# A change to a kernel

A Trainium2 kernel in raw Bass. Each change is traced through the code before it is run; then its result is given, and at the end why.

## The inputs

From the reference program:

~~~python
D_MODEL = 1024
BATCH = 1
SEQ = 256
DEPTH = 1
N_MIXERS = 4
EPS = 1e-6
CONV_WIDTH = 31
HGRN_EXPAND = 128
HGRN_HEADS = D_MODEL // HGRN_EXPAND
HGRN_CHUNK = 64
POOL_WINDOWS = (2, 4, 8, 16)
POOL_GROUPS = len(POOL_WINDOWS)
POOL_DIM = D_MODEL // POOL_GROUPS
SB_HEADS = 16
SB_HEAD_DIM = D_MODEL // SB_HEADS
SB_BLOCK = 128
MOE_GROUPS = 4
MOE_EXPERTS_PER_GROUP = 8
MOE_EXPERTS = MOE_GROUPS * MOE_EXPERTS_PER_GROUP
MOE_TOP_K = 2
MOE_HIDDEN = D_MODEL // 2
MOE_BLOCK = 128
DEPTH_2 = 2
N_A = DEPTH_2 // 2
N_B = DEPTH_2 - N_A
H_A = 16
NOPE_A = 64
ROPE_A = 32
V_A = 64
Q_LORA = 768
KV_LORA = 256
WIDTH_A = H_A * V_A
QBLOCK = 128
H_B = 16
HD_B = 64
WIDTH_B = H_B * HD_B
MOBA_BLOCK = 256
MOBA_TOPK = 3
QCHUNK = 8
THETA = 10000.0
LN_EPS = 1e-5
RMS_EPS = 1e-6
ALPHA = (2 * DEPTH_2) ** 0.25
BETA = (8 * DEPTH_2) ** (-0.25)
_drawn_inputs = setup_inputs
def setup_inputs(seed=0):
    out = dict(first_inputs(seed))
    for name, value in second_inputs(seed + 1).items():
        if name != "x":
            out[name + "_2"] = value
    return out
def setup_inputs(seed=0):
    import zlib
    import numpy as np
    out = dict(_drawn_inputs(seed))
    spreads = {}
    factors = {'ada_b': 3.007,
     'norm_mix_g': 5.403,
     'conv_b_in': 8.0,
     'conv_b_dw': 7.356,
     'conv_ln_g': 4.909,
     'conv_ln_b': 6.692,
     'moe_b_rg': 8.0,
     'moe_b_re': 8.0,
     'mla_q_norm_2': 8.0,
     'mla_kv_norm_2': 8.0}
    for name, (base, spread) in spreads.items():
        noise = np.random.default_rng([zlib.crc32(name.encode()), seed]).standard_normal(out[name].shape)
        drawn = base * np.exp(spread * noise) if base else spread * noise
        out[name] = __import__('jax').numpy.asarray(drawn.astype(out[name].dtype))
    for name, factor in factors.items():
        out[name] = (out[name] * factor).astype(out[name].dtype)
    return out
~~~

## The kernel

This version passes the check below. Parts that the changes do not touch are left out, as marked.

~~~python
from contextlib import ExitStack
import numpy as np
import concourse.bass as bass
from concourse import mybir
ALU = mybir.AluOpType
ACT = mybir.ActivationFunctionType
F32 = mybir.dt.float32
I32 = mybir.dt.int32
AX = mybir.AxisListType
P = 128
T = 256
NT = T // P
D = 1024
KD = D // P
TAPS = 31
EXPERTS = 32
# ... lines 17 to 21 left out
SLOTS_A = 2 * T
# ... lines 23 to 30 left out
NOPE, ROPE = 64, 32
QK = NOPE + ROPE
HD = 64
# ... lines 34 to 36 left out
SCALE_B = HD ** -0.5
SLOT = 4096
RING = 9
RING_C = 7
# ... lines 41 to 47 stand in the diff
GATES_AT = 13
C_IDENT, C_ONES = 0, P
R_STRICT, R_IOTA = 0, P
R_IOTA32 = R_IOTA
R_IOTA2 = P + SLOTS_A
R_COLS = 2 * P + SLOTS_A
# ... lines 54 to 59 left out
COL = {}
_at = 0
for _name, _n in VECTORS:
    COL[_name] = _at
    _at += _n
PAR = _at
def two_blocks(nc, A, out):
    with ExitStack() as ctx:
        def sb(name, shape, dt=F32):
            return ctx.enter_context(nc.sbuf_tensor(name, shape, dt))
        sems = {}
        def sem(name):
            if name not in sems:
                sems[name] = ctx.enter_context(nc.semaphore(name))
            return sems[name]
        R0 = RING * SLOT
        R = R0 + KD * T
        arena = sb("arena", [P, R + 13312])
        consts = sb("consts", [P, 2 * P])
        par = sb("par", [P, PAR])
        mod = sb("mod", [P, 48])
# ... lines 81 to 83 left out
        ps = [ctx.enter_context(nc.psum_tensor(f"bank{i}", [P, 512], F32)) for i in range(8)]
        def area(off, k, n):
            return arena[:, off:off + k * n].rearrange("p (k n) -> p k n", k=k)
        ident = consts[:, C_IDENT:C_IDENT + P]
        ones = consts[:, C_ONES:C_ONES + P]
        def col(name, j=0):
            return par[:, COL[name] + j:COL[name] + j + 1]
        a1, a2 = der[:, 8:16], der[:, 16:24]
        own = der[:, 28:40].rearrange("p (b q) -> p b q", b=BODY)
        eps6, eps5 = der[:, 24:25], der[:, 25:26]
        xT = area(R0, KD, T)
        sq = area(R + 2048, KD, T)
        h = area(R + 4096, KD, T)
# ... lines 97 to 112 stand in the diff
        xw = [area(R + 4608 + b * KD * WIN, KD, WIN) for b in range(BODY)]
        weighted = [area(R + 6144 + b * NT * P, NT, P) for b in range(BODY)]
        silu_g = arena[0:WIN, R + 6912:R + 6912 + HIDDEN]
        hid = arena[0:WIN, R + 7424:R + 7424 + HIDDEN]
        turned_e = [arena[:, R + 10240 + b * 512:R + 10752 + b * 512] for b in range(BODY)]
# ... lines 118 to 142 left out
        stats = area(R + 12312, NT, 20)
        def slot(s, k=KD, n=512):
            return arena[:, s * SLOT:s * SLOT + k * n].rearrange("p (k n) -> p k n", k=k)
        use, fills, reads = {}, [0] * 8, [0] * 8
        def plan(name, b, readers=1, counted=1):
# ... lines 148 to 169 stand in the diff
            for half in range(2):
                plan(("h2tok", t, half), 2 * t + half)
        plan("rank", 4, 1)
        for j in range(KD):
            plan(("gather", j), j % 4)
# ... lines 175 to 220 left out
        def may_fill(pe, name):
            b, _, before, _ = use[name]
            if before:
                pe.wait_ge(sem(f"bank{b}_read"), before)
            return ps[b]
        def filled(eng, name):
            b, n, _, _ = use[name]
            eng.wait_ge(sem(f"bank{b}_full"), n + 1)
            return ps[b]
        def full(name):
            return sem(f"bank{use[name][0]}_full")
        def read(name):
            return sem(f"bank{use[name][0]}_read")
        def moved(eng, name):
            b, _, _, after = use[name]
            eng.wait_ge(sem(f"bank{b}_read"), after)
# ... lines 237 to 253 stand in the diff
                chunk((kind, n), s, [(whole(s), A["w_conv_out"][n])], ("proj1", 4 * n + 3))
        CHUNKS_A = len(chunks)
        assert CHUNKS_A % RING == 0
        def next_c():
            return (RING_C - 1 + len(chunks) - CHUNKS_A) % RING_C
# ... lines 259 to 272 left out
        for kind, w in (("kv", A["w_kv"]), ("in", A["w_in_b"])):
# ... lines 274 to 283 left out
        landed, place, count = {}, {}, [0] * RING
# ... lines 285 to 292 left out
        def arrived(eng, name):
            eng.wait_ge(sem(f"slot{place[name]}"), landed[name])
            return place[name]
# ... lines 296 to 303 left out
            eng.wait_ge(sem("table_ready"), 1)
            most = eng.value_load(table[0:1, EXPERTS:EXPERTS + 1], min_val=0, max_val=T)
            return most > WIN
        S_P1, S_P2, S_W1, S_W2 = 1000, 1002, 1004, 1006
# ... lines 308 to 314 stand in the diff
                    sp.dma_start(dst, src).then_inc(sem(f"slot{s}"), 16)
# ... lines 316 to 322 stand in the diff
                sp.dma_start(whole(s), src).then_inc(sem(f"slot{s}"), 16)
            for e in range(BODY):
                for m in range(3):
                    filled(sp, chunks[CHUNKS_A - RING + 3 * e + m][3])
                    load_matrix(e, e, m)
            with sp.Fori(0, LOOPS - 1) as it:
                for b in range(BODY):
                    sp.wait_ge(gu_full, it * BODY + (b + 1))
                    load_matrix(it * BODY + (BODY + b), b, 0)
                    load_matrix(it * BODY + (BODY + b), b, 1)
                    sp.wait_ge(y_full, it * BODY + (b + 1))
                    load_matrix(it * BODY + (BODY + b), b, 2)
            for b in range(PEELED):
                e = LOOPS * BODY + b
                sp.wait_ge(gu_full, e - BODY + 1)
                load_matrix(e, b, 0)
                load_matrix(e, b, 1)
                sp.wait_ge(y_full, e - BODY + 1)
                load_matrix(e, b, 2)
            with sp.If(overflow(sp)):
                sp.wait_ge(y_full, EXPERTS)
                with sp.Fori(0, EXPERTS) as e:
                    sp.wait_ge(sem("over_done"), e * 3 + 1)
# ... lines 346 to 348 left out
                sp.wait_ge(sem("over_done"), 3 * EXPERTS + 1)
            for i in range(CHUNKS_A, len(chunks)):
# ... lines 351 to 354 left out
                elif s == RING_C - 1:
                    sp.wait_ge(gu_full, LOOPS * BODY)
                elif s < 3 * PEELED:
                    e = LOOPS * BODY + s // 3
                    sp.wait_ge(gu_full if s % 3 < 2 else y_full, e + 1)
                load(i)
            sp.wait_ge(sem("turned"), 2 * KD)
# ... lines 362 to 365 left out
            for t in range(NT):
                for side, lo, hi in (("left", 0, SPLIT), ("right", SPLIT, D)):
                    sp.wait_ge(sem(f"out_{side}"), t + 1)
                    sp.dma_start(out[0, t * P:(t + 1) * P, lo:hi], x_rows[:, t, lo:hi]) \
                        .then_inc(sem("out_done"), 16)
            sp.wait_ge(sem("out_done"), 16 * 2 * NT)
        @block.gpsimd
        def _(pool):
# ... lines 374 to 381 stand in the diff
                                       ALU.mult, ALU.add).then_inc(sem("diag_ready"), 1)
                    made += 1
            pool.wait_ge(sem("diag_used"), made)
            pool.memset(y_e, 0.0).then_inc(sem("zeros_ready"), 1)
# ... lines 386 to 389 left out
            def window(e, r, b, ready):
                place = e if r == 0 else e + (4 + EXPERTS * r)
# ... lines 392 to 394 left out
                at = pool.value_load(table[0:1, bass.ds(place, 1)], min_val=0, max_val=SLOTS_A)
# ... lines 396 to 401 left out
                pool.tensor_copy(xw[b], xg[:, :, bass.ds(at, WIN)]).then_inc(ready, 1)
# ... lines 403 to 409 left out
            pool.sem_inc(sem("over_done"), 1)
# ... lines 411 to 451 left out
            for t in range(NT):
# ... lines 453 to 457 left out
                pool.tensor_tensor(x, x, affine[:, 2, SPLIT:D], ALU.mult).then_inc(sem("right_step"), 1)
                pool.wait_ge(sem("right_step"), 2 * t + 2)
                pool.tensor_tensor(x, x, affine[:, 3, SPLIT:D], ALU.add).then_inc(sem("out_right"), 1)
        @block.scalar
        def _(act):
            act.dma_start(par[:, :], A["vectors"]).then_inc(sem("par_in"), 16)
            act.dma_start(consts[:, :], A["k_base"]).then_inc(sem("consts_in"), 16)
            act.dma_start(brow[:, :], A["router_bias"]).then_inc(sem("router_in"), 16)
            def norm_std(name, n, eps):
                bank = filled(act, name)
                to = std if name in ("ms1", "var1", "ms2") else std2
                act.activation(to, bank[:, 0:T], ACT.Sqrt, bias=eps, scale=1.0 / n).then_inc(read(name), 1)
            act.wait_ge(sem("par_in"), 16)
            act.activation(cact[:, :, :], par[:, COL["c"]:COL["c"] + 8].unsqueeze(2).broadcast_to((P, KD, 32)),
                           ACT.Silu).then_inc(sem("c_ready"), 1)
# ... lines 473 to 511 stand in the diff
                    .then_inc(sem("act_ready"), 1)
            for j in range(KD):
                moved(act, ("proj1", j))
                act.activation(sq[:, j, :], xT[:, j, :], ACT.Square).then_inc(sem("squared2"), 1)
                if j == 0:
                    act.dma_start(rc, A["k_route"]).then_inc(sem("route_in"), 16)
# ... lines 518 to 523 left out
                    .then_inc(sem("h2_ready"), 1)
            for t in range(NT):
                for half in range(2):
                    name = ("h2tok", t, half)
# ... lines 528 to 533 stand in the diff
            act.activation(small[:, 88:90], small[:, 88:90], ACT.Exp).then_inc(sem("pair_exp"), 1)
            for j in range(0, KD, 2):
                bank = filled(act, ("gather", j))
                act.activation(xg[:, j, 0:SLOTS_A], bank[:, :], ACT.Copy).then_inc(read(("gather", j)), 1)
            def silu(full_sem, n, done):
                act.wait_ge(full_sem, n)
                act.activation(silu_g, GU_BANK[WIN:2 * WIN, :], ACT.Silu).then_inc(done, 1)
            def move_turned(full_sem, n, b, done):
                act.wait_ge(full_sem, n)
                act.activation(turned_e[b], T_BANK[:, :], ACT.Copy).then_inc(done, 1)
# ... lines 544 to 559 left out
            for j in range(KD):
                moved(act, ("acc", j // 2))
                act.activation(sq2[:, j, :], xT[:, j, :], ACT.Square).then_inc(sem("squared3"), 1)
            act.dma_start(ac, A["k_mla"]).then_inc(sem("mla_in"), 16)
            act.dma_start(arena[:, R + 12352:R + 12352 + KD * ROPE], A["w_rope"][0]).then_inc(sem("wrope_in"), 16)
# ... lines 565 to 596 left out
            def attention(layer):
                for i in range(HEADS + 2):
                    if i == GATES_AT:
                        for half in range(2):
                            name = ("gates", layer, half)
                            bank = filled(act, name)
                            to = gate[:, 4 + 2 * half:6 + 2 * half, :].rearrange("p j n -> p (j n)")
                            act.activation(to, bank[:, :], ACT.Silu).then_inc(read(name), 1)
                    if i < HEADS:
                        b = i % 4
                        moved(act, ("s", layer, i))
                        act.activation(prob[:, b, 0:P], prob[:, b, 0:P], ACT.Exp, bias=smin[:, b, 0:1],
                                       scale=-1.0, accum_out=ssum[:, b, 0:1]).then_inc(sem("exp_done"), 1)
                        act.activation(prob[:, b, P:3 * P], prob[:, b, P:3 * P], ACT.Exp, bias=smin[:, b, 1:2],
                                       scale=-1.0, accum_out=ssum[:, b, 1:2]).then_inc(sem("exp_done"), 1)
# ... lines 612 to 623 left out
            def turned_back(t):
                name = ("back", t, 0)
                bank = filled(act, name)
                for j in range(KD // 2):
                    act.activation(xT[:, j, t * P:(t + 1) * P], bank[:, j * P:(j + 1) * P], ACT.Identity,
                                   bias=col("ln_b_2", j), scale=col("ln_g_2", j)).then_inc(read(name), 1)
# ... lines 630 to 634 left out
            for n in range(2):
                for j in range(KD):
# ... lines 637 to 640 left out
                    act.activation(raw_b[:, j, :], bank[:, 0:T], ACT.Copy).then_inc(read(name), 1)
                for w in range(4):
                    name = ("gate", 1, w) if n else ("v2", w // 2, w % 2)
                    bank = filled(act, name)
                    if n:
                        act.activation(gate[:, w, :], bank[:, 0:T], ACT.Silu).then_inc(read(name), 1)
                    else:
                        act.activation(v[:, w // 2, (w % 2) * 512:(w % 2 + 1) * 512], bank[:, :], ACT.Copy) \
                            .then_inc(read(name), 1)
# ... lines 650 to 652 left out
        def _(pe):
            pe.sem_inc(t_full, C_T)
            pe.wait_ge(sem("consts_in"), 16)
            def total(name, src, tiles, ready):
                bank = may_fill(pe, name)
                for k in range(tiles):
                    ready(k)
                    mm = pe.matmul(bank[:, 0:T], ones, src[:, k, :], start=(k == 0), stop=(k == tiles - 1))
                mm.then_inc(full(name), 1)
            def project(name, w, lo, m, rhs, k0=0, n=T, at=0, part=0, tiles=KD, done=True, ready=None):
                bank = ps[use[name][0]]
                for k in range(tiles):
                    if ready:
                        ready(k)
                    mm = pe.matmul(bank[part:part + m, at:at + n], w[:, k, lo:lo + m], rhs[:, k0 + k, :],
# ... lines 668 to 721 stand in the diff
                    may_fill(pe, ("proj1", j))
                    project(("proj1", j), w, (j % 4) * P, P, h,
                            ready=(lambda k: pe.wait_ge(sem("act_ready"), k + 1)) if j == 0 else None)
            total("ms2", sq, KD, lambda k: pe.wait_ge(sem("squared2"), k + 1))
# ... lines 726 to 733 left out
            mm.then_inc(full("logit_rows"), 1)
            def token_major(t, half):
# ... lines 736 to 739 left out
                mm.then_inc(full(name), 1)
# ... lines 741 to 743 left out
            for t in range(NT):
                mm = pe.transpose(bank[:, t * 64:t * 64 + CHOICES], logit_rows[:, t * P:(t + 1) * P],
                                  ident[0:CHOICES, 0:CHOICES])
            mm.then_inc(full("logit"), 1)
# ... lines 748 to 758 stand in the diff
            bank = may_fill(pe, "rank")
            strict = rc[:, R_STRICT:R_STRICT + P]
            picked = small[:, 384:448].rearrange("p (t e) -> p t e", t=NT)
            pe.matmul(bank[:, 0:32], strict, picked[:, 0, :], start=True, stop=True)
            pe.matmul(bank[:, 32:64], ones, picked[:, 0, :], start=True, stop=False)
            pe.matmul(bank[:, 32:64], strict, picked[:, 1, :], start=False, stop=True)
# ... lines 765 to 770 stand in the diff
                for t in range(NT):
                    pe.wait_ge(sem("sel_ready"), t + 1)
                    moved(pe, ("h2tok", t, j // 4))
                    mm = pe.matmul(bank[:, :], h2_tok[:, t, j * P:(j + 1) * P], sel[:, t, :],
                                   start=(t == 0), stop=(t == NT - 1))
                mm.then_inc(full(name), 1)
# ... lines 777 to 793 left out
            def down(b, w):
                for f in range(KF):
                    for half in range(2):
                        mm = pe.matmul(Y_BANK[half * WIN:(half + 1) * WIN, :], hid_t[b][:, f, :],
                                       w[:, f, half * 512:(half + 1) * 512], start=(f == 0), stop=(f == KF - 1),
                                       skip_group_check=True)
# ... lines 800 to 857 left out
            for n in range(2):
                w = slot(arrived(pe, ("cq", n)))
                for j in range(4 * n, 4 * n + 4):
                    may_fill(pe, ("cq", j))
                    project(("cq", j), w, (j % 4) * P, P, xT,
                            ready=(lambda k: pe.wait_ge(sem("x_normed"), k + 1)) if j == 0 else None)
# ... lines 864 to 917 left out
            def attention(layer, q_of, k_of, ready, w):
                for i in range(HEADS + 3):
# ... lines 920 to 937 left out
                    if i >= 3:
                        n = i - 3
                        name = ("o", layer, n // 2)
                        at = HD * (n % 2)
# ... lines 942 to 996 left out
            for n, kind in enumerate(("kv", "in")):
                for j in range(KD):
# ... lines 999 to 1001 left out
                    project(("raw", n, j), w, (j % 4) * P, P, xT,
                            ready=layer_ready if n == j == 0 else None)
# ... lines 1004 to 1029 left out
        def _(dve):
            steps = [0]
            def then(ins):
                steps[0] += 1
                ins.then_inc(sem("vector_step"), 1)
                dve.wait_ge(sem("vector_step"), steps[0])
# ... lines 1036 to 1043 left out
            def rstd_of(name):
                return inverse(name, ps[use[name][0]][:, T:2 * T])
            dve.memset(eps6, EPS).then_inc(sem("eps_ready"), 1)
            dve.memset(eps5, LN_EPS).then_inc(sem("eps_ready"), 1)
# ... lines 1048 to 1116 stand in the diff
            rstd = rstd_of("var1")
# ... lines 1118 to 1123 stand in the diff
                                         in1=xT[:, j, :], op0=ALU.mult, op1=ALU.add) \
                    .then_inc(read(("proj1", j)), 1)
            rstd = rstd_of("ms2")
            for j in range(KD):
# ... lines 1128 to 1136 left out
            dve.tensor_copy(logit_rows, bank[0:CHOICES, 0:T]).then_inc(read("logit_rows"), 1)
# ... lines 1138 to 1140 left out
            dve.tensor_copy(logit, bank[:, 0:128].rearrange("p (t e) -> p t e", t=NT)[:, :, 0:CHOICES]) \
                .then_inc(read("logit"), 1)
            moved(dve, "logit")
            gmax, m1, m2, mn = small[:, 72:74], small[:, 74:76], small[:, 76:78], small[:, 78:80]
            def first_max(values, n, most, flags, cand, picked):
                then(dve.tensor_reduce(most, values, AX.X, ALU.max))
                then(dve.tensor_tensor(flags, values, wide(most, n), ALU.is_equal))
                for t in range(NT):
                    ins = dve.scalar_tensor_tensor(out=cand[:, t, :], in0=flags[:, t, :], scalar=-64.0,
                                                   in1=iota32[:, 0:n], op0=ALU.mult, op1=ALU.add)
                    if t < NT - 1:
                        ins.then_inc(sem("first_half"), 1)
                        first[0] += 1
                then(ins)
                dve.wait_ge(sem("first_half"), first[0])
                then(dve.tensor_reduce(mn, cand, AX.X, ALU.min))
                then(dve.tensor_tensor(picked, cand, wide(mn, n), ALU.is_equal))
            first = [0]
# ... lines 1159 to 1170 left out
            first_max(em, EXPERTS, m1, flags, cand, oh1)
            then(dve.scalar_tensor_tensor(out=em.rearrange("p t e -> p (t e)"),
                                          in0=oh1.rearrange("p t e -> p (t e)"), scalar=-3 * BIG,
                                          in1=em.rearrange("p t e -> p (t e)"), op0=ALU.mult, op1=ALU.add))
# ... lines 1175 to 1180 stand in the diff
            then(dve.tensor_reduce(gsum, tmp(80, NT, 4), AX.X, ALU.add))
            then(dve.reciprocal(gp, gsum))
            dve.wait_ge(sem("pair_exp"), 1)
            then(dve.tensor_scalar(es, small[:, 88:90], 1.0, None, ALU.add))
# ... lines 1185 to 1194 left out
            dve.tensor_tensor(pos, bank[:, 0:64].rearrange("p (t e) -> p t e", t=NT),
                              start.unsqueeze(1).broadcast_to((P, NT, EXPERTS)), ALU.add).then_inc(read("rank"), 1)
# ... lines 1197 to 1200 left out
            dve.tensor_reduce(small[:, S_P2:S_P2 + 2], flags, AX.X, ALU.add).then_inc(sem("slots_known"), 1)
# ... lines 1202 to 1261 left out
            rstd = rstd_of("ms3")
# ... lines 1263 to 1299 left out
            for g in range(HEADS // 4):
# ... lines 1301 to 1310 left out
                for c in range(4):
                    part = slice(ROPE * c, ROPE * (c + 1))
                    ins = dve.tensor_tensor(qh[NOPE:QK, 4 * g + c, :], q[part], turn[part], ALU.add)
                ins.then_inc(sem("q_ready"), 1)
            mask = ac[:, A_MASK:A_MASK + T]
            def attention(layer, scale):
                for i in range(HEADS + 4):
                    if i < HEADS:
# ... lines 1319 to 1323 left out
                        dve.tensor_tensor_reduce(out=prob[:, b, 0:P], in0=bank[:, 0:P], in1=mask[:, P:T],
                                                 scale=-scale, scalar=3e38, op0=ALU.add, op1=ALU.min,
                                                 accum_out=smin[:, b, 0:1]).then_inc(sem("scores_part"), 1)
                        dve.wait_ge(sem("scores_part"), HEADS * layer + i + 1)
                        dve.tensor_tensor_reduce(out=prob[:, b, P:3 * P], in0=bank[:, P:3 * P], in1=mask,
                                                 scale=-scale, scalar=3e38, op0=ALU.add, op1=ALU.min,
# ... lines 1330 to 1376 left out
            for t in range(NT):
                name = ("back", t, 1)
                bank = filled(dve, name)
                for j in range(KD // 2):
                    dve.tensor_scalar(xT[:, 4 + j, t * P:(t + 1) * P], bank[:, j * P:(j + 1) * P],
                                      col("ln_g_2", 4 + j), col("ln_b_2", 4 + j), ALU.mult, ALU.add) \
                        .then_inc(read(name), 1)
            dve.wait_ge(sem("moba_in"), 16)
            half_hd = HD // 2
            for n in range(2):
                for j in range(KD):
# ... lines 1388 to 1390 left out
                    for lo in range(0, P, half_hd):
                        to = lo + half_hd if lo % HD == 0 else lo - half_hd
                        ins = dve.tensor_tensor(turned[to:to + half_hd, j, :], bank[lo:lo + half_hd, 0:T],
                                                ac[lo:lo + half_hd, A_SIN:A_SIN + T], ALU.mult)
                        if lo < P - half_hd:
                            steps[0] += 1
                            ins.then_inc(sem("vector_step"), 1)
                    ins.then_inc(read(name), 1)
# ... lines 1399 to 1401 left out
                    to = qb if n else kb
# ... lines 1403 to 1405 left out
            out_norm(1)
def tiles(w, n):
    k = w.shape[0] // P
    return w.reshape(k, P, w.shape[1] // n, n).transpose(2, 1, 0, 3).reshape(-1, P, k * n)
# ... lines 1410 to 1422 stand in the diff
        "w_rope": tiles(mla[:, D:D + ROPE], ROPE),
        "w_gate_a": tiles(mla[:, D + ROPE:], 512),
        "w_ukv": tiles(a["mla_w_ukv_2"][0], 2048),
        "w_uq": tiles(a["mla_w_uq_2"][0], 384),
# ... lines 1427 to 1460 left out
def kernel(**inputs):
# ... lines 1462 to 1464 left out
    arrays, A = {}, {}
# ... lines 1466 to 1468 left out
    for name, a in given.items():
        arrays[f"in_{name}"] = a
        A[name] = nc.dram_tensor(f"in_{name}", a.shape, mybir.dt.from_np(a.dtype), kind="ExternalInput").ap()
# ... lines 1472 to 1475 left out
~~~

## The check

Each version is built for the chip and then run in the instruction-level simulator with its race detector on. The run must end, and the outputs must be finite and agree with the reference within bounds. A version can fail by a data race, a semaphore race, a deadlock, NaN or inf, wrong values, a read of memory that it has not written, or a refusal by the build. The simulator fills memory that was never written with NaN and refuses most reads of bytes that still belong to an earlier tile.

## Change 1, to the kernel above

~~~diff
--- before.py
+++ after.py
@@ -41,7 +41,9 @@
 BODY = 3
 LOOPS = EXPERTS // BODY
 PEELED = EXPERTS - LOOPS * BODY
-PE_TAPS = 7
+PE_TAPS = (7, 7, 7, 7, 8, 8, 8, 8)
+LAST = KD - 1
+PE_ORDER = (0, 1, 2, 3, 4, LAST, 5, 6)
 DIAGS = 8
 SPLIT = 640
 ROWS_AT = 13
@@ -97,16 +99,16 @@
         u = area(R + 6144, KD, TAPS - 1 + T)
         y = area(R + 8432, KD, T)
         sg = area(R + 10480, 4, T)
-        diag = area(R + 11504, DIAGS, P)
-        cact = area(R + 13040, KD, 32)
-        ada_rows = arena[:, R + 12528:R + 13040]
+        diag = area(R, DIAGS, P)
+        cact = area(R + 12288, KD, 32)
+        ada_rows = arena[:, R + 1024:R + 1536]
         std = arena[:, R + 6144:R + 6144 + T]
         scaled = area(R, KD, T)
         h2 = area(R + 4608, KD, T)
         h2_tok = area(R + 6656, NT, D)
         small = arena[:, R + 9216:R + 10240]
         sel = area(R + 10240, NT, SLOTS_A)
-        rc = arena[:, R + 12528:R + 12528 + R_COLS]
+        rc = arena[:, R + 12544:R + 12544 + R_COLS]
         wr = arena[:, R + 8704:R + 8704 + KD * CHOICES].rearrange("p (k n) -> p k n", k=KD)
         logit_rows = small[0:CHOICES, 640:640 + T]
         xg = area(R, KD, PADDED)
@@ -148,22 +150,26 @@
             use[name] = (b, fills[b], reads[b], reads[b] + readers)
             fills[b] += counted
             reads[b] += readers
-        plan("ms1", 7)
-        plan(("ada", 0), 6)
-        plan(("mod", 0), 5)
+        plan("ms1", 3)
+        for i in range(4):
+            plan(("ada", i), i % 2)
+            plan(("mod", i), 2)
         for j in range(KD):
             plan(("glu_a", j), 2 * (j % 2))
             plan(("glu_g", j), 2 * (j % 2) + 1)
-        for pair in range(KD // 2):
-            plan(("conv", pair), 4 + pair % 2, readers=2, counted=0)
-        for g in (1, 2):
-            plan(("ada", g), 5 + g)
-            plan(("mod", g), g - 1)
-        plan("mean1", 6, readers=0)
-        plan("var1", 7)
+        for j in range(KD):
+            plan(("conv", j), 4 + j % 4, counted=0)
+        plan("late", 0, counted=0)
+        for i, b in ((4, 1), (6, 2), (8, 3)):
+            plan(("ada", i), b)
+            plan(("mod", i), b)
+        plan("mean1", 4, readers=0)
+        plan("var1", 5)
         for j in range(KD):
             plan(("proj1", j), j % 4)
         plan("ms2", 7)
+        plan(("ada", 10), 6)
+        plan(("mod", 10), 6)
         plan("logit_rows", 4)
         plan("logit", 5)
         for t in range(NT):
@@ -237,17 +243,21 @@
         def partly_moved(eng, name, n):
             b, _, before, _ = use[name]
             eng.wait_ge(sem(f"bank{b}_read"), before + n)
+        def rows_of(i):
+            return sq[:, 0:2, :].rearrange("p j n -> p (j n)") if i == 10 else ada_rows
+        def diags_through(j):
+            return sum(PE_TAPS[c] for c in PE_ORDER[:PE_ORDER.index(j) + 1])
         def whole(s, n=SLOT):
             return arena[:, s * SLOT:s * SLOT + n]
         chunks = []
         def chunk(name, s, parts, last):
             chunks.append((name, s, parts, last))
         order = [("ada", i) for i in range(4)] + [("glu", i) for i in range(4)] \
-            + [("ada", i) for i in range(4, 12)] + [("proj1", 0), ("proj1", 1)]
+            + [("ada", i) for i in range(4, 10)] + [("proj1", 0), ("proj1", 1), ("ada", 10), ("ada", 11)]
         for i, (kind, n) in enumerate(order):
             s = i % RING
             if kind == "ada":
-                chunk((kind, n), s, [(whole(s), A["w_ada"][n])], ("ada", n // 4))
+                chunk((kind, n), s, [(whole(s), A["w_ada"][n])], ("ada", n if n < 4 else n - n % 2))
             elif kind == "glu":
                 chunk((kind, n), s, [(whole(s), A["w_glu"][n])], ("glu_g", 2 * n + 1))
             else:
@@ -308,7 +318,6 @@
         block = ctx.enter_context(nc.Block())
         @block.sync
         def _(sp):
-            sp.dma_start(arena[:, R0:R], A["x_columns"]).then_inc(sem("x_in"), 16)
             def load(i):
                 _, s, parts, _ = chunks[i]
                 for dst, src in parts:
@@ -316,7 +325,16 @@
             for i in range(CHUNKS_A):
                 if i >= RING:
                     filled(sp, chunks[i - RING][3])
-                load(i)
+                if chunks[i][0] == ("ada", 3):
+                    half = SLOT // 2
+                    s = chunks[i][1]
+                    sp.dma_start(whole(s, half), A["w_ada"][3][:, 0:half]).then_inc(sem("ada_half"), 16)
+                    sp.dma_start(arena[:, s * SLOT + half:(s + 1) * SLOT], A["w_ada"][3][:, half:SLOT]) \
+                        .then_inc(sem(f"slot{s}"), 16)
+                else:
+                    load(i)
+                if chunks[i][0] == ("ada", 1):
+                    sp.dma_start(arena[:, R0:R], A["x_columns"]).then_inc(sem("x_in"), 16)
             def load_matrix(e, b, m):
                 s = 3 * b + m
                 src = expert_w[m][bass.ds(e, 1)].rearrange("e p n -> p (e n)")
@@ -374,8 +392,8 @@
             pool.wait_ge(sem("consts_in"), 16)
             pool.wait_ge(sem("par_in"), 16)
             made = 0
-            for j in range(KD):
-                for w in range(PE_TAPS):
+            for j in PE_ORDER:
+                for w in range(PE_TAPS[j]):
                     if made >= DIAGS:
                         pool.wait_ge(sem("diag_used"), made - DIAGS + 1)
                     pool.tensor_scalar(diag[:, made % DIAGS, :], ident, col("conv_w_dw", w * KD + j), 0.0,
@@ -473,39 +491,50 @@
             act.wait_ge(sem("x_in"), 16)
             for j in range(KD):
                 act.activation(sq[:, j, :], xT[:, j, :], ACT.Square).then_inc(sem("squared0"), 1)
+            def ada_row(i, at, n):
+                bank = filled(act, ("ada", i))
+                act.activation(rows_of(i)[:, at * P:(at + n) * P], bank[:, 0:n * P], ACT.Copy) \
+                    .then_inc(read(("ada", i)), 1)
+            ada_row(0, 0, 1)
             act.wait_ge(sem("eps_ready"), 2)
             norm_std("ms1", D, eps6)
-            moved(act, ("mod", 0))
-            for j in range(KD):
-                act.wait_ge(sem("h_scaled"), j + 1)
-                act.activation(h[:, j, :], h[:, j, :], ACT.Identity, bias=mod[:, j:j + 1]) \
-                    .then_inc(sem("h_ready"), 1)
+            for i in (1, 2):
+                ada_row(i, i, 1)
+            for i in range(4):
+                if i == 3:
+                    ada_row(3, 3, 1)
+                act.wait_ge(sem("a1_ready"), i + 1)
+                act.activation(h[:, 2 * i, :], h[:, 2 * i, :], ACT.Identity, bias=mod[:, 2 * i:2 * i + 1],
+                               scale=a1[:, 2 * i:2 * i + 1]).then_inc(sem("h_even"), 1)
             def sigmoid(j):
                 bank = filled(act, ("glu_g", j))
                 if j >= 4:
                     moved(act, ("glu_a", j - 4))
                 act.activation(sg[:, j % 4, :], bank[:, 0:T], ACT.Sigmoid, bias=col("conv_b_in", KD + j)) \
                     .then_inc(read(("glu_g", j)), 1)
-            def convolved(pair):
-                act.wait_ge(sem("conv_done"), 2 * pair + 2)
-                bank = ps[use[("conv", pair)][0]]
-                for c in range(2):
-                    j = 2 * pair + c
-                    act.activation(y[:, j, :], bank[:, c * T:(c + 1) * T], ACT.Identity, bias=col("conv_b_dw", j)) \
-                        .then_inc(read(("conv", pair)), 1)
-            for j in range(5):
+            def convolved(j):
+                act.wait_ge(sem("diag_used"), diags_through(j))
+                bank = ps[use[("conv", j)][0]]
+                act.activation(y[:, j, :], bank[:, 0:T], ACT.Copy).then_inc(read(("conv", j)), 1)
+            for j in range(4):
                 sigmoid(j)
-            convolved(0)
-            sigmoid(5)
-            sigmoid(6)
-            convolved(1)
-            sigmoid(7)
-            convolved(2)
-            convolved(3)
+            for j in range(4):
+                convolved(j)
+                sigmoid(j + 4)
+            convolved(4)
+            ada_row(4, 0, 2)
+            act.wait_ge(sem("diag_used"), diags_through(LAST))
+            bank = ps[use["late"][0]]
+            act.activation(y[:, LAST, :], bank[:, 0:T], ACT.Copy).then_inc(read("late"), 1)
+            ada_row(6, 2, 2)
+            convolved(5)
+            convolved(6)
             for j in range(KD):
                 act.wait_ge(sem("centred1"), j + 1)
                 act.activation(sq[:, j, :], y[:, j, :], ACT.Square).then_inc(sem("squared1"), 1)
             norm_std("var1", D, eps6)
+            filled(act, ("mod", 4))
+            ada_row(8, 0, 2)
             for j in range(KD):
                 act.wait_ge(sem("normed1"), j + 1)
                 act.activation(h[:, j, :], y[:, j, :], ACT.Silu, bias=col("conv_ln_b", j)) \
@@ -528,6 +557,8 @@
                     bank = filled(act, name)
                     act.activation(h2_tok[:, t, half * 512:(half + 1) * 512], bank[:, :], ACT.Copy) \
                         .then_inc(read(name), 1)
+            filled(act, ("mod", 6))
+            ada_row(10, 2, 2)
             act.wait_ge(sem("group_shifted"), 1)
             act.activation(small[:, 80:88], small[:, 80:88], ACT.Exp).then_inc(sem("group_exp"), 1)
             act.wait_ge(sem("pair_shifted"), 1)
@@ -668,54 +699,82 @@
                                    start=(k == 0), stop=(k == tiles - 1))
                 if done:
                     mm.then_inc(full(name), 1)
-            total("ms1", sq, KD, lambda k: pe.wait_ge(sem("squared0"), k + 1))
-            def ada(g):
+            def ada(first, n):
                 pe.wait_ge(sem("c_ready"), 1)
-                bank = may_fill(pe, ("ada", g))
-                for i in range(4):
-                    w = slot(arrived(pe, ("ada", 4 * g + i)))
+                bank = may_fill(pe, ("ada", first))
+                for i in range(n):
+                    if first == 3:
+                        pe.wait_ge(sem("ada_half"), 16)
+                        w = slot(place["ada", 3])
+                    else:
+                        w = slot(arrived(pe, ("ada", first + i)))
                     for k in range(KD):
+                        if first == 3 and k == KD // 2:
+                            arrived(pe, ("ada", 3))
                         for c in range(4):
                             mm = pe.matmul(bank[32 * c:32 * c + 32, i * P:(i + 1) * P], cact[:, k, :],
                                            w[:, k, c * P:(c + 1) * P], start=(k == 0), stop=(k == KD - 1),
                                            skip_group_check=True)
-                mm.then_inc(full(("ada", g)), 1)
-            def ada_columns(g):
-                bank = may_fill(pe, ("mod", g))
-                moved(pe, ("ada", g))
-                for i in range(4):
-                    mm = pe.transpose(bank[:, i * P:(i + 1) * P], ada_rows[:, i * P:(i + 1) * P], ident)
-                mm.then_inc(full(("mod", g)), 1)
-            ada(0)
-            ada_columns(0)
+                mm.then_inc(full(("ada", first)), 1)
+            def ada_columns(first, at, n, to):
+                bank = may_fill(pe, ("mod", first))
+                moved(pe, ("ada", first))
+                for i in range(n):
+                    mm = pe.transpose(bank[:, to + i * P:to + (i + 1) * P],
+                                      rows_of(first)[:, (at + i) * P:(at + i + 1) * P], ident)
+                mm.then_inc(full(("mod", first)), 1)
+            for b in range(4, 8):
+                pe.matmul(ps[b][:, 0:T], ones, consts[:, 0:T], start=True, stop=True).then_inc(sem("primed"), 1)
+            ada(0, 1)
+            ada(1, 1)
+            ada_columns(0, 0, 1, 0)
+            total("ms1", sq, KD, lambda k: pe.wait_ge(sem("squared0"), k + 1))
+            ada(2, 1)
+            ada_columns(1, 1, 1, 0)
+            ada_columns(2, 2, 1, 0)
+            ada(3, 1)
+            ada_columns(3, 3, 1, 0)
             def glu(j):
                 w = slot(arrived(pe, ("glu", j // 2)))
                 may_fill(pe, ("glu_a", j))
                 project(("glu_a", j), w, (j % 2) * P, P, h,
-                        ready=(lambda k: pe.wait_ge(sem("h_ready"), k + 1)) if j == 0 else None)
+                        ready=(lambda k: pe.wait_ge(sem("h_odd" if k % 2 else "h_even"), k // 2 + 1))
+                        if j == 0 else None)
                 may_fill(pe, ("glu_g", j))
                 project(("glu_g", j), w, 256 + (j % 2) * P, P, h)
+            made = [0]
             def convolve(j):
-                bank = may_fill(pe, ("conv", j // 2))
+                n = PE_TAPS[j]
+                if j == LAST:
+                    to = may_fill(pe, "late")[:, 0:T]
+                else:
+                    to = ps[use[("conv", j)][0]][:, 0:T]
+                    pe.wait_ge(sem("chain_odd" if j % 2 else "chain_even"), j // 2 + 1)
                 pe.wait_ge(sem("u_edge"), 1)
                 moved(pe, ("glu_a", j))
-                for w in range(PE_TAPS):
-                    made = j * PE_TAPS + w
-                    pe.wait_ge(sem("diag_ready"), made + 1)
-                    mm = pe.matmul(bank[:, (j % 2) * T:(j % 2 + 1) * T], diag[:, made % DIAGS, :],
-                                   u[:, j, w:w + T], start=(w == 0), stop=(w == PE_TAPS - 1))
+                for w in range(n):
+                    pe.wait_ge(sem("diag_ready"), made[0] + 1)
+                    mm = pe.matmul(to, diag[:, made[0] % DIAGS, :], u[:, j, w:w + T],
+                                   start=(j == LAST and w == 0), stop=(w == n - 1), skip_group_check=True)
                     mm.then_inc(sem("diag_used"), 1)
-            glu(0)
-            for j in range(1, KD + 1):
-                if j < KD:
-                    glu(j)
-                convolve(j - 1)
-            ada(1)
-            ada(2)
-            ada_columns(1)
-            ada_columns(2)
-            total("mean1", y, KD, lambda k: moved(pe, ("conv", k // 2)))
+                    made[0] += 1
+            for j in range(4):
+                glu(j)
+            for j in range(4):
+                convolve(j)
+                glu(4 + j)
+            convolve(4)
+            ada(4, 2)
+            convolve(LAST)
+            ada_columns(4, 0, 2, 2 * P)
+            ada(6, 2)
+            convolve(5)
+            ada_columns(6, 2, 2, 2 * P)
+            convolve(6)
+            total("mean1", y, KD, lambda k: moved(pe, ("conv", k)))
             total("var1", sq, KD, lambda k: pe.wait_ge(sem("squared1"), k + 1))
+            ada(8, 2)
+            ada_columns(8, 0, 2, 2 * P)
             for n in range(2):
                 w = slot(arrived(pe, ("proj1", n)))
                 for j in range(4 * n, 4 * n + 4):
@@ -748,11 +807,13 @@
             token_major(0, 1)
             token_major(1, 0)
             token_major(1, 1)
+            ada(10, 2)
+            ada_columns(10, 2, 2, 2 * P)
             def open_sums(n):
                 pe.wait_ge(sem(f"bank{4 + n}_read"), BEFORE_EXPERTS[4 + n])
                 pe.matmul(ACC[n][:, :], ones[0:1, :], y_e[0:1, :], start=True, stop=False, skip_group_check=True)
             pe.wait_ge(sem("zeros_ready"), 1)
-            for n in (2, 3, 1):
+            for n in (3, 1):
                 open_sums(n)
             pe.wait_ge(sem("chosen"), 1)
             pe.wait_ge(sem("route_in"), 16)
@@ -765,6 +826,7 @@
             pe.matmul(bank[:, 64:96], ones, picked[:, 0, :], start=True, stop=False)
             pe.matmul(bank[:, 64:96], ones, picked[:, 1, :], start=False, stop=True).then_inc(full("rank"), 1)
             open_sums(0)
+            open_sums(2)
             for j in range(KD):
                 name = ("gather", j)
                 bank = may_fill(pe, name)
@@ -1048,69 +1110,78 @@
             rstd = rstd_of("ms1")
             dve.memset(u[:, :, 0:TAPS - 1], 0.0).then_inc(sem("u_edge"), 1)
             dve.wait_ge(sem("par_in"), 16)
-            def ada_row(g):
-                bank = filled(dve, ("ada", g))
-                dve.tensor_copy(ada_rows, bank[:, :]).then_inc(read(("ada", g)), 1)
-            def modulation(g):
-                bank = filled(dve, ("mod", g))
-                dve.tensor_tensor(mod[:, 16 * g:16 * g + 16].rearrange("p (i c) -> p i c", i=4),
-                                  bank[:, :].rearrange("p (i c n) -> p i c n", i=4, c=4)[:, :, :, 0],
-                                  par[:, 16 * g:16 * g + 16].rearrange("p (i c) -> p i c", i=4),
-                                  ALU.add).then_inc(read(("mod", g)), 1)
-                moved(dve, ("mod", g))
-            ada_row(0)
-            modulation(0)
-            then(dve.scalar_tensor_tensor(out=a1, in0=mod[:, 8:16], scalar=1.0,
-                                          in1=par[:, COL["norm_mix_g"]:COL["norm_mix_g"] + 8],
-                                          op0=ALU.add, op1=ALU.mult))
             dve.wait_ge(sem("x_in"), 16)
             for j in range(KD):
-                dve.scalar_tensor_tensor(out=h[:, j, :], in0=xT[:, j, :], scalar=a1[:, j:j + 1], in1=rstd,
-                                         op0=ALU.mult, op1=ALU.mult).then_inc(sem("h_scaled"), 1)
+                dve.tensor_tensor(h[:, j, :], xT[:, j, :], rstd, ALU.mult).then_inc(sem("x_scaled"), 1)
+            def by_side(a, i):
+                return a[:, 0:16].rearrange("p (s j) -> p s j", s=2)[:, :, 2 * i:2 * i + 2]
+            for i in range(4):
+                bank = filled(dve, ("mod", i))
+                dve.tensor_tensor(by_side(mod, i),
+                                  bank[:, 0:P].rearrange("p (s j n) -> p s j n", s=2, j=2)[:, :, :, 0],
+                                  by_side(par, i), ALU.add).then_inc(read(("mod", i)), 1)
+                moved(dve, ("mod", i))
+                at = slice(2 * i, 2 * i + 2)
+                dve.scalar_tensor_tensor(out=a1[:, at], in0=mod[:, 8 + 2 * i:10 + 2 * i], scalar=1.0,
+                                         in1=par[:, COL["norm_mix_g"] + 2 * i:COL["norm_mix_g"] + 2 * i + 2],
+                                         op0=ALU.add, op1=ALU.mult).then_inc(sem("a1_ready"), 1)
+                dve.wait_ge(sem("a1_ready"), i + 1)
+                dve.wait_ge(sem("x_scaled"), KD)
+                j = 2 * i + 1
+                dve.tensor_scalar(h[:, j, :], h[:, j, :], a1[:, j:j + 1], mod[:, j:j + 1], ALU.mult, ALU.add) \
+                    .then_inc(sem("h_odd"), 1)
+            def modulation(i):
+                bank = filled(dve, ("mod", i))
+                dve.tensor_tensor(mod[:, 4 * i:4 * i + 8],
+                                  bank[:, 2 * P:4 * P].rearrange("p (c n) -> p c n", c=8)[:, :, 0],
+                                  par[:, 4 * i:4 * i + 8], ALU.add).then_inc(read(("mod", i)), 1)
+                moved(dve, ("mod", i))
             def merge_glu(j):
                 bank = filled(dve, ("glu_a", j))
                 moved(dve, ("glu_g", j))
                 dve.scalar_tensor_tensor(out=u[:, j, TAPS - 1:], in0=bank[:, 0:T], scalar=col("conv_b_in", j),
                                          in1=sg[:, j % 4, :], op0=ALU.add, op1=ALU.mult) \
                     .then_inc(read(("glu_a", j)), 1)
-            taps = TAPS - PE_TAPS
-            def tap(pair, first_tap, last_tap):
-                bank = ps[use[("conv", pair)][0]]
-                for w in range(first_tap, last_tap):
-                    for c in range(2):
-                        j = 2 * pair + c
-                        if w == 0:
-                            moved(dve, ("glu_a", j))
-                            dve.wait_ge(sem("diag_used"), PE_TAPS * (2 * pair + 2))
-                        else:
-                            dve.wait_ge(sem("tap_done"), pair * 2 * (taps - 1) + 2 * (w - 1) + c + 1)
-                        done = sem("conv_done") if w == taps - 1 else sem("tap_done")
-                        to = bank[:, c * T:(c + 1) * T]
-                        dve.scalar_tensor_tensor(out=to, in0=u[:, j, PE_TAPS + w:PE_TAPS + w + T],
-                                                 scalar=col("conv_w_dw", (PE_TAPS + w) * KD + j), in1=to,
-                                                 op0=ALU.mult, op1=ALU.add).then_inc(done, 1)
+            taps_done = [0, 0]
+            def tap(j, i):
+                to, w, side = ps[use[("conv", j)][0]][:, 0:T], PE_TAPS[j] + i, j % 2
+                done = sem("tap_odd" if side else "tap_even")
+                if i == 0:
+                    moved(dve, ("glu_a", j))
+                    dve.wait_ge(sem("primed"), 4)
+                    if j >= 4:
+                        moved(dve, ("conv", j - 4))
+                    ins = dve.tensor_scalar(to, u[:, j, w:w + T], col("conv_w_dw", w * KD + j), col("conv_b_dw", j),
+                                            ALU.mult, ALU.add)
+                else:
+                    dve.wait_ge(done, taps_done[side])
+                    ins = dve.scalar_tensor_tensor(out=to, in0=u[:, j, w:w + T], scalar=col("conv_w_dw", w * KD + j),
+                                                   in1=to, op0=ALU.mult, op1=ALU.add)
+                if w == TAPS - 1:
+                    ins.then_inc(sem("chain_odd" if side else "chain_even"), 1)
+                else:
+                    ins.then_inc(done, 1)
+                    taps_done[side] += 1
+            FIRST_TAPS = 12
             dve.wait_ge(sem("u_edge"), 1)
-            merge_glu(0)
-            merge_glu(1)
-            for pair in range(KD // 2):
-                if pair < KD // 2 - 1:
-                    merge_glu(2 * pair + 2)
-                    tap(pair, 0, taps // 2)
-                    merge_glu(2 * pair + 3)
-                    tap(pair, taps // 2, taps)
-                else:
-                    tap(pair, 0, taps * 2 // 3)
-                    ada_row(1)
-                    tap(pair, taps * 2 // 3, taps)
-            modulation(1)
-            ada_row(2)
-            modulation(2)
-            then(dve.scalar_tensor_tensor(out=a2, in0=mod[:, 32:40], scalar=1.0,
-                                          in1=par[:, COL["norm_ffn_g"]:COL["norm_ffn_g"] + 8],
-                                          op0=ALU.add, op1=ALU.mult))
+            for j in range(KD + 1):
+                if j < KD:
+                    merge_glu(j)
+                for i in range(FIRST_TAPS):
+                    if j < KD:
+                        tap(j, i)
+                    if j and PE_TAPS[j - 1] + FIRST_TAPS + i < TAPS:
+                        tap(j - 1, FIRST_TAPS + i)
+            moved(dve, "late")
+            dve.wait_ge(sem("chain_odd"), LAST // 2 + 1)
+            bank = ps[use[("conv", LAST)][0]]
+            dve.tensor_tensor(y[:, LAST, :], bank[:, 0:T], y[:, LAST, :], ALU.add) \
+                .then_inc(read(("conv", LAST)), 1)
+            modulation(4)
+            modulation(6)
             bank = filled(dve, "mean1")
             for j in range(KD):
-                moved(dve, ("conv", j // 2))
+                moved(dve, ("conv", j))
                 dve.scalar_tensor_tensor(out=y[:, j, :], in0=bank[:, 0:T], scalar=-1.0 / D, in1=y[:, j, :],
                                          op0=ALU.mult, op1=ALU.add).then_inc(sem("centred1"), 1)
             dve.wait_ge(sem("centred1"), KD)
@@ -1118,6 +1189,10 @@
             for j in range(KD):
                 dve.scalar_tensor_tensor(out=y[:, j, :], in0=y[:, j, :], scalar=col("conv_ln_g", j), in1=rstd,
                                          op0=ALU.mult, op1=ALU.mult).then_inc(sem("normed1"), 1)
+            modulation(8)
+            then(dve.scalar_tensor_tensor(out=a2, in0=mod[:, 32:40], scalar=1.0,
+                                          in1=par[:, COL["norm_ffn_g"]:COL["norm_ffn_g"] + 8],
+                                          op0=ALU.add, op1=ALU.mult))
             for j in range(KD):
                 bank = filled(dve, ("proj1", j))
                 dve.scalar_tensor_tensor(out=xT[:, j, :], in0=bank[:, 0:T], scalar=mod[:, 16 + j:17 + j],
@@ -1175,6 +1250,7 @@
             first_max(em, EXPERTS, m2, flags, cand, oh2)
             dve.tensor_tensor(picked, oh1, oh2, ALU.add).then_inc(sem("chosen"), 1)
             dve.tensor_tensor(small[:, 88:90], m2, m1, ALU.subtract).then_inc(sem("pair_shifted"), 1)
+            modulation(10)
             dve.wait_ge(sem("group_exp"), 1)
             gsum, gp, es, w1, w2 = (small[:, 520:522], small[:, 522:524], small[:, 524:526],
                                     small[:, S_W1:S_W1 + 2], small[:, S_W2:S_W2 + 2])
@@ -1410,13 +1486,16 @@
 def laid_out(a):
     vectors = [a[name].reshape(-1, P).T for name, _ in VECTORS]
     glu = a["conv_w_in"][0].reshape(D, 2, 4, 256).transpose(0, 2, 1, 3).reshape(D, 2 * D)
+    ada = a["ada_w"][0]
+    sides = ada[:, 0:2 * D].reshape(D, 2, 4, 2 * P).transpose(0, 2, 1, 3).reshape(D, 2 * D)
+    ada = np.concatenate([sides, ada[:, 2 * D:]], 1)
     mla = a["mla_w_in_2"][0]
     out = {
         "x_columns": tiles(a["x"][0].T, T)[0],
         "vectors": np.concatenate(vectors, 1),
         "router_bias": np.concatenate([a["moe_b_rg"], a["moe_b_re"]], 1),
         "w_router": tiles(np.concatenate([a["moe_w_rg"][0], a["moe_w_re"][0]], 1), CHOICES),
-        "w_ada": tiles(a["ada_w"][0], 512),
+        "w_ada": tiles(ada, 512),
         "w_glu": tiles(glu, 512),
         "w_conv_out": tiles(a["conv_w_out"][0], 512),
         "w_cq": tiles(mla[:, 0:D], 512),
~~~

### Trace

1. The hunks in order.
 - Constants: PE_TAPS becomes a tuple (sum 60); LAST=7; PE_ORDER=(0,1,2,3,4,7,5,6).
 - Areas: diag moves to R..R+1024, ada_rows to R+1024..R+1536, cact to R+12288..12544, rc to R+12544..R+13312.
 - Plan: new banks for ms1, ada, mod, conv, "late", mean1, var1 and ada/mod 10.
 - Helpers rows_of and diags_through; chunk order and last readers.
 - SP: x load after ada 1; ada 3 split over sem ada_half and its slot sem.
 - Pool: diag loop in PE_ORDER.
 - ACT: ada_row copies, h even columns, convolved(j), late.
 - PE: priming, ada pieces, convolve on top of vector taps, ada(10), open_sums order.
 - DVE: h scaling, modulation, two-chain taps, LAST add.
 - Host: w_ada columns permuted.

2. Sizes. R_COLS = 256+512 = 768, so rc ends at R+13312, the arena end. cact is 8*32=256, ending at R+12544 where rc begins. stats at R+12312 and w_rope at R+12352 are later uses. Is cact still live when rc loads? They no longer overlap. This matters because ada(10) reads cact late. No overlap with cact.

3. diag at R..R+1024 and ada_rows at R+1024..1536. sq is at R+2048, so no overlap there. scaled is area(R, 8, 256), R..R+2048, written after ms2; it covers ada_rows. rows_of(10) uses sq[:,0:2,:], R+2048..2560. scaled ends at R+2048. The last ada_rows reads are the transposes of ada_columns(8), whose completion precedes modulation(8) on DVE; scaled comes later. Diag is last read by convolve(6), before mean1. Closed.

4. rows_of(10) in sq: ms2's total reads sq; ACT writes rows after filled(("mod",6)), which is an old count. Who orders the ACT write behind PE's ms2 reads? ada_row(10) waits for filled(("ada",10)), a PE increment issued after ms2's matmuls, which complete in program order. h2 at R+4608 and h2_tok at R+6656 do not meet it. xg is area(R,KD,PADDED), written at the gather after rank; xg covers R..about R+4608. The ACT gather copies come after chosen, pair_exp and filled(gather), and gather matmuls come after ada_columns(10) on PE. Closed. Only columns 256..512 of rows are written and read: ada_row(10,2,2) writes 2P..4P; columns(10,2,2,2P) reads at=2, 2P..4P. sq[:,0:2] is contiguous 512 columns. Closed.

5. Ada bank layout. ada(first,n) writes bank[32c.., i*P], n pieces. ada_row(i, at, n) copies bank[:,0:nP] into rows at*P. ada(4,2): chunks 4,5. Transposed into bank 2P..4P: column (i*P + 32c). modulation takes rearrange "p (c n)" c=8, n=32: element 0 of each 32-block, 8 values, chunks i, i+1, four each, into mod[:,4i:4i+8]. With i=4: mod 16..24. i=6: 24..32; i=8: 32..40; i=10: 40..48. The transposed layout: transpose of row piece [128 rows (32c+r), 128 cols] gives out[p, 32c+r]. Good.
 For i<4: chunk i holds side-permuted columns: s, 2i..2i+1 blocks of P. sides reshaped (D,2,4,256) to (D,4,2,256): chunk i = [shift cols 256i.., scale cols 256i..]. Blocks c = 2s+j. by_side(mod,i) maps s,j to 8s+2i+j. bank view p (s j n), n=32. Correct.

6. Bank plan counts. ada/mod i<4: ada 0 bank 0, 1 bank 1, 2 bank 0, 3 bank 1; mods bank 2; ms1 bank 3. PE order: ada0, ada1, columns0, ms1, ada2 (waits bank0_read 1: ACT's ada_row(0)), columns1 waits bank2_read 1 (DVE mod 0).
 Deadlock question: ACT does Square x8, ada_row(0), norm_std ms1 (needs PE ms1), rows 1,2. PE: columns0 needs ada_row(0); ms1 needs squares already issued. DVE: rstd_of("ms1") first, then mod 0. PE's ada2 needs only ada_row 0. columns1 needs ada row 1 and mod 0 read. ACT then waits a1_ready i+1, before i=3 does ada_row(3). PE's ada(3) waits bank1_read 1, from ada_row(1). columns3 waits mod 2 read. ACT at i=2 waits a1_ready 3, from mod 2, from columns2, which needs row 2. All precede. ada_row(3) then needs ada(3). No cycle.
 rstd_of reads banks' T:2T: inverse presumably writes bank 3 T:2T. h uses rstd until x_scaled; glu_g(0) in bank 1, glu_a(1) bank 2, glu_g(1) bank 3 columns 0:T. Different columns, but is DVE reading bank 3 while PE writes it? glu(1) follows glu(0), which waits h_odd, and that follows x_scaled KD. Closed.

7. ada_rows ranges 0..4P for i=0..3: ada_row(4,0,2) overwrites rows 0,1; PE transposes 0,1 completed before ada(4). Row 6 writes 2P.. over rows 2,3; done. Row 8 writes 0..2P over row 4's: ACT waits filled(mod 4). mod 4 in bank 1, fill after columns(4). Closed. Row 10 uses a different area. Its filled wait is harmless.

8. Conv banks with counted=0: bank 4: conv 0, conv 4; banks 5..7: conv 1,5; 2,6; 3,7. Priming writes ps[4..7][:,0:T] with start=True, setting has_written; sem primed 4. DVE taps then write, PE accumulates with start=False over set bits, as the Trainium skill's PSUM page allows on engine-written data. consts[:,0:T] 256 wide; consts_in waited. For conv 4 the bits remain set. DVE overwrites after moved(conv, 0), one reader each. For j=7 (LAST): bank 7 receives only DVE taps, PE part in "late" bank 0. reads of bank7: conv 3 =1, conv 7 =2 by DVE add. Good.
 PE convolve(j) waits chain_even j//2+1 for even. Chains on each side are sequential: 0,2,4,6 even; 1,3,5,7 odd. tap final increments the chain sem, not tap sem. Is DVE completion of the chain tap implied ordered? Yes by chain wait.
 Does wait_ge(done, taps_done[side]) suffice? Two interleaved instructions j and j-1 have different sides. Each side's previous tap, but the first taps of j+1 on a side begin after chain j-1's last tap; banks differ. First tap i=0 of j=2 increments tap_even to taps_done+1 while the previous ones were all waited. Chain's final tap of j-1 is unwaited by DVE, different sem. Ordered.

9. Tap counts. tap(j,i) for w=PE_TAPS+i, up to 30. j=0: 24 taps, i=0..23: first 12, then 12+i while 7+12+i<31, i<12. All 24. j=4: 23 taps, i<11. Last w=30 hit. Good. bank collision: PE writes bank 4 for conv 0 while DVE works banks 5/6. DVE's next for bank 4 is conv 4, waits ACT read. ACT waits diag_used. Good.

10. "late" plan: bank 0, counted=0, one reader, placed after glu_a/g. may_fill waits bank0_read before: ada0, ada2, glu_a 0,2,4,6 = 6. Reader ACT. LAST's sem diag_used diags_through(7) = 36+8=44, correct as PE_ORDER position. Does glu_a 6 exist in bank 0, used before late: merge_glu(6) on DVE happens at j=6. convolve(LAST) also waits glu_a 7. Diag ring: pool made order 28,36,44,52,60 matches PE order 0..4,7,5,6. Good.
 Does DVE reach merge_glu(7) while PE stalls? merge(7) needs glu 7, before convolve(4). merge_glu(4) needs glu 4 after convolve(0) needing chain_even 1, done at DVE j=1. merge_glu(j=4) after j=3. sigmoid(4) after convolved(0). DVE tap(4,0) needs conv 0 moved. glu(7) after convolve(3), chain_odd 2, complete at DVE j=4. Then tap(5,0) requires convolved(1). tap(7,0) requires convolved(3). Good. tap(4..) fine.
 ada(4,2) uses bank 1: may_fill waits glu_g 6 read by ACT... sigmoid(6) after convolved(2). Good. Order ACT: convolved(4), ada_row(4), late. PE: convolve(4), ada(4), LAST, columns(4). Columns(4) bank 1 waits ada 4 read; fine. ada(6) bank 2: reads mod0-3, glu_a 1,3,5,7. DVE modulation(4) after its tap loop; PE never waits on it before convolve(6)? ada(8) bank 3, no. proj1 1 waits mod 4 read; fine.
 Bank collision: columns(4) in bank 1 at 2P..4P versus nothing.

11. SP chunk waits. The chunk ring is 18: ada 0-3, glu 0-3, ada 4 in slots 0..8; ada 5..9 slots 0..4, proj1 0,1 slots 5,6, ada 10,11 slots 7,8. Ada 5's load waits ada 0 filled. Index 13 (ada 9, slot 4) waits glu_g 1. Index 17 waits for ("ada",4). Later expert matrices: filled(sp, chunks[9+3e+m][3]): slot 0's is ada 5 → ("ada",4). Slots 5,6 proj1. Slot 7,8 → ada 10. Bank 6 full for ada 10: e=2, m=1. Expert loads fine; RING=9. counts bank 6: fills of conv uncounted. ada10 full counted 1, mod10 2. Do CHUNKS_A 18%9 hold. Yes.
 Ada 3: half on ada_half; arrived(ada 3) uses the slot sem 16 for the other half: landed likely 16*len(parts)=16. PE waits ada_half for k<4, arrived at k==4: columns 4*512=2048=half. Good. Slot 3's second use: landed 32. Good.

12. ACC banks: open_sums(n) targets bank 4+n. open_sums(2) is bank 6, moved after rank, BEFORE_EXPERTS[6] presumably reads[6], waiting for modulation(10). DVE performs modulation(10) after chosen; PE issues rank after chosen. ACT: ada_row(10) before group_exp; DVE waits at modulation(10) for columns 10, PE issued earlier. ACT's ada_row needs h2tok copies. No cycle. Bank 7 (n=3) reads ms2; n=1 bank 5 logit.
 mean1 in bank 4: readers 0, DVE reads it; var1 bank 5 written by PE after squares. logit_rows bank 4 waits reads conv 0,4 =2 only, but follows later dependencies. total mean1 writes bank 4 0:T after may_fill 2. Mean1's k loop moved(conv,k): bank 7 read 2 is DVE's add. ms2 bank 7 waits 2. var1 bank 5 before=2, satisfied. rank in bank 4.

13. The y LAST add: y written by ACT for late, moved(dve,"late") then DVE add in place, increment bank7_read 2; other readers wait on it. centred1 waits moved(conv,j). Conv bias: DVE adds col conv_b_dw in tap 0 and ACT copies only. LAST similarly. DVE's y add depends on final chain_odd 4 = 7//2+1. Correct.
 bank0 read by ACT late; proj1 0 waits it.

14. a2 and mod use. a1_ready ACT reads mod and a1: a1 increment follows moved. ACT's h even waits a1_ready, but also needs x_scaled for h[:,2i]. ACT waits only a1_ready i+1. For i=0: DVE issued x_scaled instructions before; a1_ready's instruction completes later on the strict FIFO VectorE. A strict race detector needs order: mod add issued after the scalings, its completion waited by moved. The queue is in-order, and the Trainium skill says ScalarE/VectorE queues are strict FIFO, so a later completion follows the earlier writes; whether h is visible is carried by completion order. The same transfer is relied on elsewhere, such as merged counts where only the last of KD increments is awaited (squared sems, qh). PE's h_odd likewise. Closed.

15. ACT reading xT for Square waits x_in; DVE also. u edge memset at R+6144 aliases std (R+6144..6400). norm_std ms1 writes std; rstd_of inverse reads std before memset, unchanged order. Pool's diag previously at R+11504; the new R..R+1024 has no earlier holder. Priming consts valid.

16. Weighing. Every traced chain, count and area closed. The riskiest new access is PE accumulation onto DVE-written taps with start=False, closed by the priming matmuls with "primed" and chain_even/odd waits. Left-out lines (stats, BEFORE_EXPERTS, mod users) could still disagree, but nothing printed shows it. The forecast is a pass.

Verdict before the run: it passes the check (chance of passing: 77 in 100).

### Result

The version passed the check. It also gave the right result on a Trainium2 chip.

## Why change 1 passed

A near version failed with a data race:

~~~text
PsumBankConflict: PSUM bank conflict (core 0): DVE READ(bank4) and the earlier PE WRITE(bank4) both use PSUM bank 4, partitions 0-31, and nothing orders them: the earlier instruction is PE instruction #207 and engine DVE is only synchronized with PE instructions through #188.
Prior Instruction I-1670 :  PE Matmult wait:S[diag_ready]>=3 out=[dt.float32@bank4_set:[[512, 128], [1, 256]]] in=[dt.float32@arena_set+45058:[[52224, 128], [1, 256]], dt.float32@arena_set+50672:[[52224, 128], [1, 128]]] start_tensor_calc=False stop_tensor_calc=False tile_size=(128, 128) tile_position=(0, 0)  update:S[diag_used]++1
[cut]
~~~

From that version to this one (the hunks that bear on the fault; 9 others are left out):

~~~diff
--- before.py
+++ after.py
@@ -151,15 +151,15 @@
             fills[b] += counted
             reads[b] += readers
-        plan("ms1", 7)
+        plan("ms1", 3)
         for i in range(4):
-            plan(("ada", i), 4 + i % 2)
-            plan(("mod", i), 6)
+            plan(("ada", i), i % 2)
+            plan(("mod", i), 2)
         for j in range(KD):
             plan(("glu_a", j), 2 * (j % 2))
             plan(("glu_g", j), 2 * (j % 2) + 1)
-        for pair in range(KD // 2):
-            plan(("conv", pair), 4 + pair % 2, readers=2, counted=0)
-        plan("late", 7)
-        for i, b in ((4, 6), (6, 0), (8, 1)):
+        for j in range(KD):
+            plan(("conv", j), 4 + j % 4, counted=0)
+        plan("late", 0, counted=0)
+        for i, b in ((4, 1), (6, 2), (8, 3)):
             plan(("ada", i), b)
             plan(("mod", i), b)
@@ -510,8 +514,7 @@
                     .then_inc(read(("glu_g", j)), 1)
             def convolved(j):
-                act.wait_ge(sem("conv_full"), j + 1)
-                bank = ps[use[("conv", j // 2)][0]]
-                act.activation(y[:, j, :], bank[:, (j % 2) * T:(j % 2 + 1) * T], ACT.Copy) \
-                    .then_inc(read(("conv", j // 2)), 1)
+                act.wait_ge(sem("diag_used"), diags_through(j))
+                bank = ps[use[("conv", j)][0]]
+                act.activation(y[:, j, :], bank[:, 0:T], ACT.Copy).then_inc(read(("conv", j)), 1)
             for j in range(4):
                 sigmoid(j)
@@ -743,5 +749,5 @@
                     to = may_fill(pe, "late")[:, 0:T]
                 else:
-                    to = ps[use[("conv", j // 2)][0]][:, (j % 2) * T:(j % 2 + 1) * T]
+                    to = ps[use[("conv", j)][0]][:, 0:T]
                     pe.wait_ge(sem("chain_odd" if j % 2 else "chain_even"), j // 2 + 1)
                 pe.wait_ge(sem("u_edge"), 1)
@@ -753,5 +759,4 @@
                     mm.then_inc(sem("diag_used"), 1)
                     made[0] += 1
-                pe.sem_inc(full("late") if j == LAST else sem("conv_full"), 1)
             for j in range(4):
                 glu(j)
@@ -1138,14 +1143,13 @@
                                          in1=sg[:, j % 4, :], op0=ALU.add, op1=ALU.mult) \
                     .then_inc(read(("glu_a", j)), 1)
-            def half_bank(j):
-                return ps[use[("conv", j // 2)][0]][:, (j % 2) * T:(j % 2 + 1) * T]
             taps_done = [0, 0]
             def tap(j, i):
-                to, w, side = half_bank(j), PE_TAPS[j] + i, j % 2
+                to, w, side = ps[use[("conv", j)][0]][:, 0:T], PE_TAPS[j] + i, j % 2
                 done = sem("tap_odd" if side else "tap_even")
                 if i == 0:
                     moved(dve, ("glu_a", j))
+                    dve.wait_ge(sem("primed"), 4)
                     if j >= 4:
-                        partly_moved(dve, ("conv", j // 2 - 2), side + 1)
+                        moved(dve, ("conv", j - 4))
                     ins = dve.tensor_scalar(to, u[:, j, w:w + T], col("conv_w_dw", w * KD + j), col("conv_b_dw", j),
                                             ALU.mult, ALU.add)
~~~

The risk is PE accumulating one channel block while VectorE is still running the taps of another. `plan(("conv", j), 4 + j % 4, counted=0)` prevents a shared bank: while PE convolves block 0 in bank 4, the waits let VectorE be only in the taps of blocks 1 to 3, in banks 5 to 7. Bank 4 returns to VectorE only for block 4, after `moved(dve, ("conv", j - 4))`. ACT's read of block 0 comes before that, and it waits for `diags_through(0)` = 7 increments attached to matmuls.

The near version used `plan(("conv", pair), 4 + pair % 2, ...)` and two halves of one bank. The message's PE write waits `diag_ready` >= 3, targets columns 0 to 255 of bank 4 and reads arena 45058. That is block 0, w = 2. The VectorE read is not named; it is likely a tap of block 1 in columns 256 to 511. The near version's `chain_even` made PE wait for block 0's taps, but nothing made block 1's taps wait for PE.

The rule is in the message and the PSUM page: ordering is per bank and quadrant, so disjoint columns do not help. The kernel before change 1 held both blocks' taps behind `PE_TAPS * (2 * pair + 2)` on `diag_used`.

The near version also signalled through `pe.sem_inc`, which the PSUM page says is no completion signal. That fault alone was not run.

The trace in hindsight. Step 9 decided it: "PE writes bank 4 for conv 0 while DVE works banks 5/6", with block 4 held behind ACT's read. It leaves out block 3 in bank 7, which the waits also allow at that time and which is just as separate. Step 8 closes the accumulation with the priming matmuls.

One example in step 14 is false: "only the last of KD increments is awaited (squared sems". The `total` calls on the squared sems wait `k + 1` for every k. The `qh` example supports the point in another form: `q_ready` is incremented only by the last of four writes.

Among the steps resting on left-out lines or a guess: step 4 on the width of `xg`, step 6 on `inverse` ("presumably"), step 11 on `landed` ("likely 16") and step 12 on `BEFORE_EXPERTS` ("presumably"). The pass on simulator and chip shows no failure from these doubts, without showing the unseen lines.

To carry over. When VectorE chains and PE accumulation are overlapped in PSUM, list which bank each engine uses at the same moment, including blocks that share a bank by halves, and find the completion wait between every such pair.
